# A change to a kernel

A Trainium2 kernel in raw Bass. Each change is traced through the code before it is run; then its result is given, and at the end why.

## The inputs

From the reference program:

~~~python
D_MODEL = 1024
BATCH = 1
SEQ = 256
DEPTH = 1
DEC_BATCH = 1
DEC_SEQ = 512
PAST_LEN = 128
GRID_W = 64
N_MEM = 256
ATT_HEADS = 8
ATT_KV_HEADS = 2
HEAD_DIM = 64
ATT_WIDTH = ATT_HEADS * HEAD_DIM
KV_WIDTH = ATT_KV_HEADS * HEAD_DIM
Q_BLOCK = 128
ROPE_THETA = 10000.0
ROPE_AXIS_DIM = HEAD_DIM // 2
CONV_WIDTH = D_MODEL - ATT_WIDTH
CONV_KSIZE = 31
MIX_WIDTH = ATT_WIDTH + CONV_WIDTH
IN_WIDTH = ATT_WIDTH + 2 * KV_WIDTH + 2 * CONV_WIDTH
MEM_HEADS = 4
MEM_HEAD_DIM = D_MODEL // MEM_HEADS
N_GROUPS = 4
EXPERTS_PER_GROUP = 8
N_EXPERTS = N_GROUPS * EXPERTS_PER_GROUP
TOP_K = 2
D_EXPERT = 256
LN_EPS = 1e-5
RMS_EPS = 1e-6
DEEPNORM_ALPHA = (2.0 * DEPTH) ** 0.25
DEEPNORM_BETA = (8.0 * DEPTH) ** -0.25
kernel_name = 'hybrid_bidir_encoder_gqa_conformer_hmoe'
~~~

The reference program's inputs, by name, type and shape:

~~~text
x_prompt: float32 [1, 256, 1024]
x_sample: float32 [1, 512, 1024]
mem_prompt: float32 [1, 256, 1024]
mem_sample: float32 [1, 256, 1024]
ln_in_g: float32 [1024]
ln_in_b: float32 [1024]
ln_mem_g: float32 [1024]
ln_mem_b: float32 [1024]
w_in: float32 [1, 1024, 1792]
q_norm_g: float32 [1, 64]
k_norm_g: float32 [1, 64]
conv_w: float32 [1, 31, 512]
conv_b: float32 [1, 512]
conv_ln_g: float32 [1, 512]
conv_ln_b: float32 [1, 512]
w_mix_out: float32 [1, 1024, 1024]
ln1_g: float32 [1, 1024]
ln1_b: float32 [1, 1024]
w_cq: float32 [1, 1024, 1024]
w_ck: float32 [1, 1024, 1024]
w_cv: float32 [1, 1024, 1024]
w_co: float32 [1, 1024, 1024]
ln2_g: float32 [1, 1024]
ln2_b: float32 [1, 1024]
w_router_g: float32 [1, 1024, 4]
b_router_g: float32 [1, 4]
w_router_e: float32 [1, 4, 1024, 8]
b_router_e: float32 [1, 4, 8]
w_e_gate: float32 [1, 32, 1024, 256]
w_e_up: float32 [1, 32, 1024, 256]
w_e_down: float32 [1, 32, 256, 1024]
ln3_g: float32 [1, 1024]
ln3_b: float32 [1, 1024]
~~~

## The kernel

This version passes the check below. Parts that the changes do not touch are left out, as marked.

~~~python
from contextlib import ExitStack
import concourse.bass as bass
from concourse import mybir
F32 = mybir.dt.float32
BF16 = mybir.dt.bfloat16
I32 = mybir.dt.int32
U32 = mybir.dt.uint32
ALU = mybir.AluOpType
ACT = mybir.ActivationFunctionType
AX = mybir.AxisListType
P = 128
D = 1024
KC = D // P
SEQS = ((0, 256), (256, 512))
T = sum(n for _, n in SEQS)
NT = T // P
TILES = [(s, i) for s, (t0, n) in enumerate(SEQS) for i in range(t0 // P, (t0 + n) // P)]
HEADS, KV_HEADS, HD = 8, 2, 64
PAIRS = HEADS // KV_HEADS
NQK = HEADS + KV_HEADS
CONV, TAPS = 512, 31
# ... lines 22 to 25 left out
CONV_AT = tuple(t0 + 2 * PAD * s for s, (t0, n) in enumerate(SEQS))
# ... lines 27 to 52 left out
def self_units():
    out, n = [], 0
    for s, (t0, length) in enumerate(SEQS):
# ... lines 56 to 61 left out
def cross_units():
    out, n = [], 0
    for s, (t0, length) in enumerate(SEQS):
# ... lines 65 to 72 left out
STEPS = len(SELF) // 2
GQ = 2 * P
QKT_AT = {3: (2, 3), 6: (4, 5)}
CK_AT = {0: (0, 1), 1: (2, 3)} | {k: (n + 4,) for n, k in enumerate((2, 3, 4, 5, 6, 7, 8, 10, 11, 13, 14, 15))}
MIX_AT = {18 + n: n for n in range(8)}
MEAN_AT, VAR_AT = 9, 12
SILU_AT = {VAR_AT + 3: (0, 1), VAR_AT + 4: (2, 3)}
TERMS = ("P1", "P2", "P6", "P7", "P4", "P5", "P3")
CQ_CHUNKS = KC // 2
# ... lines 82 to 87 stand in the diff
    blocks = [("pair", n, n + 1) for n in range(0, FIXED, 2)]
    ranks, pos = [], FIXED
    nxt = {"B": 0, "M": RANK_CAP.index(128), "P": RANK_CAP.index(64)}
    for what in MIX:
        if what == "P":
            blocks.append(("pair", pos, pos + 1))
        else:
            blocks += [("one", pos, half) for half in range(2 if what == "B" else 1)]
        for _ in range(2 if what == "P" else 1):
# ... lines 97 to 200 left out
def encoder(nc, x, mem, w_slabs, lnp, ln_cols, rope_cos, rope_sin, q_gain, k_gain, cpar_dram, w_router, b_router,
# ... lines 202 to 204 left out
    h2_dram = nc.dram_tensor("h2_rows", [T, D], F32).ap()
    pair_dram = nc.dram_tensor("pair_rows", [2 * T, D], F32).ap()
    table_dram = nc.dram_tensor("slot_table", [T * NE, 2], I32).ap()
    with ExitStack() as ctx:
        def sb(name, shape, dt=F32):
            return ctx.enter_context(nc.sbuf_tensor(name, shape, dt))
        def sem(name):
            return ctx.enter_context(nc.semaphore(name))
        ps = ctx.enter_context(nc.psum_tensor("ps", [P, 8, 512], F32))
        hres = sb("hres", [P, NT, D])
# ... lines 215 to 219 left out
        gb = sb("gb", [P, 2, D])
        memx = sb("memx", [P, 2 * D])
# ... lines 222 to 232 left out
        gb1 = early[:, 0:2 * D].rearrange("p (a d) -> p a d", a=2)
        sig = scr[:, 0:2 * T].rearrange("p (c t) -> p c t", c=2)
        gbf = gb[:, :, :].rearrange("p a d -> p (a d)")
        mT = [a.rearrange("p (k t) -> p k t", k=4) for a in (gbf, scr[:, 2 * T:2 * T + 2048])]
        o = 2 * T + 2048
        xgb = scr[:, o:o + 2 * D].rearrange("p (a d) -> p a d", a=2)
        cos_raw = scr[:, o + 2 * D:o + 2 * D + 128].rearrange("p (i d) -> p i d", i=4)
        sin_raw = scr[:, o + 2 * D + 128:o + 2 * D + 256].rearrange("p (i d) -> p i d", i=4)
# ... lines 241 to 243 left out
        rtmp = [memx[:, 640 * n:640 * (n + 1)].rearrange("p (h d) -> p h d", h=NQK) for n in range(2)]
# ... lines 245 to 249 left out
        cstd = memx[:, 0:T]
        part = memx[:, 1280:1280 + T]
# ... lines 252 to 254 left out
        mxS = {f"S{n + 1}": memx[:, 512 * n:512 * (n + 1)].rearrange("p (k t) -> p k t", k=4) for n in range(4)}
# ... lines 256 to 261 left out
        cvS = {name: a.rearrange("p (k t) -> p k t", k=4) for name, a in
               (("S1", cat[:, 4096:5120]), ("S2", cat[:, 5120:6144]), ("S3", memx[:, 0:1024]), ("S4", memx[:, 1024:2048]))}
# ... lines 264 to 270 left out
        coU = [memx[:, 1024 * a:1024 * a + 512] for a in range(CO_PAIRS)]
        coV = [memx[:, 1024 * a + 512:1024 * a + 1024] for a in range(CO_PAIRS)]
# ... lines 273 to 288 left out
        prob = [memx[:, 512 * n:512 * (n + 1)] for n in range(4)]
        mrow = [memx[:, D * n:D * (n + 1)] for n in range(2)]
# ... lines 291 to 294 left out
        xg = [hT[:, D * n:D * (n + 1)] for n in range(2)]
        xT = [hT[:, D * (2 + n):D * (3 + n)].rearrange("p (k t) -> p k t", k=KC) for n in range(2)]
        yo = [hT[:, D * (4 + n):D * (5 + n)] for n in range(2)]
        act_g = [memx[:, 256 * n:256 * (n + 1)] for n in range(2)]
        hid = [memx[:, 512 + 256 * n:512 + 256 * (n + 1)] for n in range(2)]
        hidT = [memx[:, 1024 + 256 * n:1024 + 256 * (n + 1)].rearrange("p (k t) -> p k t", k=2) for n in range(2)]
        prow = [(cat if n % 2 == 0 else scr)[:, D * (n // 2):D * (n // 2 + 1)] for n in range(2 * NT)]
        hot = [[hT[:, 4096 + 384 * n:4096 + 384 * (n + 1)].bitcast(BF16).rearrange("p (t r) -> p t r", t=NT)
                for n in (2 * m, 2 * m + 1)] for m in range(2)]
        ident = sb("ident", [P, P])
        ones = sb("ones", [P, P])
        ones_c = sb("ones_c", [P, P])
        before = sb("before", [P, P])
        ones_h = sb("ones_h", [P, P], BF16)
        before_h = sb("before_h", [P, P], BF16)
        qtab = sb("qtab", [P, 2, 4, HD])
        ktab = sb("ktab", [P, 2, 4, HD])
        qkg = sb("qkg", [P, 2, HD])
        lncol = sb("lncol", [P, 4, KC])
        cpar = sb("cpar", [P, CC, TAPS + 3])
        epsv = sb("epsv", [P, 2])
        stats = sb("stats", [P, 2, 2, 6])
# ... lines 317 to 322 stand in the diff
        nmax = sb("nmax", [P, 4])
        rsum = sb("rsum", [P, 4])
        rinv = sb("rinv", [P, 4])
        wr = sb("wr", [P, KC, NR])
        br = sb("br", [P, NR])[:, :]
        tvals = sb("tvals", [P, NT, 2, 2], I32)
        slots = sb("slots", [P, 2, NT], U32)
        tabs = sb("tabs", [P, 4, 2 * NE], U32)
        tab = sb("tab", [P, BLOCKS * NE * 2 + 2], I32)
        tinit = tab[:, 0:T * NE // P * 2]
        gidx = [sb(f"gidx{n}", [P, 1], U32) for n in range(2)]
        sidx = [sb(f"sidx{n}", [P, 1], U32) for n in range(2)]
# ... lines 335 to 340 stand in the diff
        def rv(*shape, of="early"):
            n, area = 1, areas[of]
            for k in shape:
                n *= k
            a = area[0][:, area[1]:area[1] + n]
            area[1] += n
            assert area[1] <= area[2]
            if len(shape) == 2:
                return a.rearrange("p (a b) -> p a b", a=shape[0])
# ... lines 350 to 358 left out
        both = rv(NT * NE // 2).bitcast(BF16).rearrange("p (t e) -> p t e", t=NT)
# ... lines 360 to 384 left out
        bank_full = [sem(f"bank_full{b}") for b in range(8)]
        bank_free = [sem(f"bank_free{b}") for b in range(8)]
        first_in = sem("first_in")
        slab_in = [sem(f"slab_in{n}") for n in range(3)]
        x_in = [sem(f"x_in{n}") for n in range(NT)]
        mem_in = [sem(f"mem_in{n}") for n in range(2)]
        gb_in, gb1_in, xgb_in, conv_in, small_in, rope_in = sem("gb_in"), sem("gb1_in"), sem("xgb_in"), sem("conv_in"), sem("small_in"), sem("rope_in")
        const_pool, const_ready = sem("const_pool"), sem("const_ready")
        ln_stats, ln_coef, ln_hat, ln_gain, ln_done = (sem(n) for n in
                                                       ("ln_stats", "ln_coef", "ln_hat", "ln_gain", "ln_done"))
        lncol_in, resid_done = sem("lncol_in"), sem("resid_done")
        dve_step, pool_step = sem("dve_step"), sem("pool_step")
        conv_done = sem("conv_done")
        rqk_ready = sem("rqk_ready")
        u_first, u_ready = sem("u_first"), sem("u_ready")
        mx_combined = sem("mx_combined")
        combined, cv_combined, co_combined = sem("combined"), sem("cv_combined"), sem("co_combined")
        qkv_raw, rot_ready = sem("qkv_raw"), sem("rot_ready")
        tabs_ready = sem("tabs_ready")
        conv_sq, conv_norm, conv_out = sem("conv_sq"), sem("conv_norm"), sem("conv_out")
        part_added, chan_sum, sq_halved, sq_sum = sem("part_added"), sem("chan_sum"), sem("sq_halved"), sem("sq_sum")
        max_ready, inv_ready, prob_ready = sem("max_ready"), sem("inv_ready"), sem("prob_ready")
        h2_stored, route_exp, route_const, route_dve = sem("h2_stored"), sem("route_exp"), sem("route_const"), sem("route_dve")
        table_init, slots_ready, table_done, tab_in = sem("table_init"), sem("slots_ready"), sem("table_done"), sem("tab_in")
        counts_in, ctl_ready = sem("counts_in"), sem("ctl_ready")
        wgu_in = [sem(f"wgu_in{n}") for n in range(GU_SLOTS)]
        wd_in = [sem(f"wd_in{n}") for n in range(D_SLOTS)]
        rows_in = [sem(f"rows_in{n}") for n in range(2)]
        rows_out = [sem(f"rows_out{n}") for n in range(2)]
        gidx_ready, sidx_ready, index_seen = sem("gidx_ready"), sem("sidx_ready"), sem("index_seen")
        rowsT_full, rowsT_a, rowsT_d = sem("rowsT_full"), sem("rowsT_a"), sem("rowsT_d")
        gu_full, silu_done, hid_ready, down_full, yo_a, yo_d = (
            sem(n) for n in ("gu_full", "silu_done", "hid_ready", "down_full", "yo_a", "yo_d"))
        hidT_full, hidT_done = sem("hidT_full"), sem("hidT_done")
        order_ready, ranked, scratch_done = sem("order_ready"), sem("ranked"), sem("scratch_done")
        low_ready = sem("low_ready")
# ... lines 421 to 426 stand in the diff
            b, n = place[key]
            eng.wait_ge(bank_full[b], n + 1)
            return ps[:, b, :]
        def was_read(eng, key):
            b, n = place[key]
            eng.wait_ge(bank_free[b], n + 1)
        def later(n):
            return not isinstance(n, int) or n >= 1
        def free(key):
# ... lines 436 to 450 left out
        LN_3 = [LN_2[-1] + 1 + i for i in range(NT)]
        SHORT = (LN_2[-1], LN_3[-1])
# ... lines 453 to 457 left out
        def dones(n):
            return n + 1 - len(FOLD)
        @block.sync
        def _(sp):
            def bcast(v):
                return v.rearrange("(a d) -> a d", a=1).to_broadcast([P, v.shape[0]])
            def load_gb(n):
                sp.dma_start(gb[:, 0, :], bcast(lnp[2 * n])).then_inc(gb_in, 16)
                sp.dma_start(gb[:, 1, :], bcast(lnp[2 * n + 1])).then_inc(gb_in, 16)
            def chunks(w, in_dram=False):
                return w.rearrange("(k p) c -> p k c", p=P) if in_dram else w.rearrange("p (k c) -> p k c", k=KC)
            def load_slab(n):
# ... lines 470 to 473 left out
                if slab_names[n] in ("mix0", "mix1"):
# ... lines 475 to 478 left out
                    sp.dma_start(dst[:, PAIRS:KC, :],
                                 w[512:D, :].rearrange("(k p) c -> p k c", p=P)).then_inc(slab_in[n % 3], 16)
                    return
                sp.dma_start(dst, w.rearrange("(k p) c -> p k c", p=P)).then_inc(slab_in[n % 3], 16)
            sp.dma_start(hres[:, 0, :], x[0:P, :]).then_inc(x_in[0], 16)
            sp.dma_start(hres[:, 1, :], x[P:2 * P, :]).then_inc(x_in[1], 16)
# ... lines 485 to 488 left out
            for i in range(2, NT):
                sp.dma_start(hres[:, i, :], x[i * P:(i + 1) * P, :]).then_inc(x_in[i], 16)
# ... lines 491 to 534 left out
            for i in range(NT):
# ... lines 536 to 539 left out
                sp.wait_ge(ln_done, dones(LN_2[i]))
                sp.dma_start(h2_dram[i * P:(i + 1) * P, :], hres[:, i, :]).then_inc(h2_stored, 16)
# ... lines 542 to 562 left out
                with sp.If(2 * i < n_over):
                    for b in range(2):
                        e = sp.value_load(ctl[0:1, bass.ds(1 + 2 * i + b, 1)], min_val=0, max_val=NE - 1)
                        sp.wait_ge(down_full, NSB + 2 * i)
                        load_gu(b, e)
                        load_d(b, e)
            sp.wait_ge(prow_used, 1)
            for i in range(NT):
                for k in range(2):
# ... lines 572 to 578 stand in the diff
            if n in LN_X:
                return hres[:, LN_X.index(n), :], None, None
            if n in LN_M:
                return mrow[LN_M.index(n) % 2], None, None
            if n in LN_1:
                return hres[:, LN_1.index(n), :], gb1[:, 0, :], gb1[:, 1, :]
            for ns in (LN_2, LN_3):
                if n in ns:
                    return hres[:, ns.index(n), :], gb[:, 0, :], gb[:, 1, :]
        def gb_wait(eng, n):
            if n in LN_1:
                eng.wait_ge(gb1_in, 32)
            else:
                eng.wait_ge(gb_in, 32 * (1 + [n in ns for ns in (LN_2, LN_3)].index(True)))
        def pool_coef(pool, n, link):
            pool.wait_ge(ln_stats, n + 1)
            if n - 2 in SHORT:
                pool.wait_ge(ln_done, dones(n - 2))
# ... lines 597 to 602 left out
        def pool_gain(pool, n):
            if n in SHORT or n in FOLD:
                return
            rows, g, _ = ln_rows(n)
            gb_wait(pool, n)
            pool.wait_ge(ln_hat, hats(n))
            nc.gpsimd.tensor_tensor(rows, rows, g, ALU.mult).then_inc(ln_gain, 1)
        def act_hat(act, n):
            if n in SHORT:
                return
            rows, _, _ = ln_rows(n)
            act.wait_ge(ln_coef, n + 1)
            nc.scalar.activation(rows, rows, ACT.Identity, bias=lnc[:, n % 2, 1:2],
                                 scale=lnc[:, n % 2, 0:1]).then_inc(ln_hat, 1)
        def dve_stats(dve, n, link):
            rows, _, _ = ln_rows(n)
            if n >= 2:
                dve.wait_ge(ln_coef, n - 1)
            for j in range(2):
                last = nc.vector.bn_stats(stats[:, n % 2, j, :], rows[:, 512 * j:512 * (j + 1)])
            link(last)
            nc.vector.bn_aggr(mv[:, n % 2, :], stats[:, n % 2, :, :]).then_inc(ln_stats, 1)
            if n in SHORT:
                dve.wait_ge(ln_stats, n + 1)
        def dve_bias(dve, n, link):
            rows, g, b = ln_rows(n)
            gb_wait(dve, n)
            if n in SHORT:
                link(nc.vector.scalar_tensor_tensor(out=rows, in0=rows, scalar=mv[:, n % 2, 0:1], in1=g,
                                                    op0=ALU.subtract, op1=ALU.mult))
                dve.wait_ge(ln_coef, n + 1)
                nc.vector.scalar_tensor_tensor(out=rows, in0=rows, scalar=lnc[:, n % 2, 0:1], in1=b,
                                               op0=ALU.mult, op1=ALU.add).then_inc(ln_done, 1)
                return
            dve.wait_ge(ln_gain, gains(n))
            nc.vector.tensor_tensor(rows, rows, b, ALU.add).then_inc(ln_done, 1)
        @block.gpsimd
        def _(pool):
            steps = [0]
            def link(ins):
                steps[0] += 1
                ins.then_inc(pool_step, 1)
                pool.wait_ge(pool_step, steps[0])
# ... lines 646 to 648 left out
            g.memset(ident[:, :], 0.0).then_inc(const_pool, 1)
            g.memset(ones_c[:, :], 1.0 / CONV).then_inc(const_pool, 1)
            g.memset(epsv[:, :], LN_EPS).then_inc(const_pool, 1)
            pool.wait_ge(const_pool, 4)
            g.affine_select(out=ident[:, :], in_=ident[:, :], compare_op=ALU.not_equal, fill=1.0, base=0,
# ... lines 654 to 660 left out
            def norms(ns, lag=1):
                for k, n in enumerate(ns):
                    pool_coef(pool, n, link)
                    if k >= lag:
                        pool_gain(pool, ns[k - lag])
                for n in ns[len(ns) - lag:]:
                    pool_gain(pool, n)
            def residual_rows(tiles):
                pool.wait_ge(xgb_in, 32)
                for i in tiles:
                    full(pool, ("hT", 0, i, 0))
                    full(pool, ("hT", 0, i, 1))
                    link(g.tensor_tensor(hres[:, i, :], hres[:, i, :], xgb[:, 0, :], ALU.mult))
                    g.tensor_tensor(hres[:, i, :], hres[:, i, :], xgb[:, 1, :], ALU.add).then_inc(resid_done, 1)
# ... lines 675 to 684 left out
            norms(LN_M[0:2])
            residual_rows(range(4, NT))
            pool.wait_ge(rope_in, 64)
            for tabx, gi in ((qtab, 0), (ktab, 1)):
# ... lines 689 to 693 left out
            norms(LN_M[2:MT])
# ... lines 695 to 705 left out
            for s, (t0, length) in enumerate(SEQS):
# ... lines 707 to 709 left out
            for s, (t0, length) in enumerate(SEQS):
# ... lines 711 to 720 left out
            norms(LN_1, lag=0)
# ... lines 722 to 748 left out
            norms(LN_2, lag=0)
# ... lines 750 to 807 left out
            with pool.If(n_over > 0):
# ... lines 809 to 819 left out
                with pool.Fori(0, LIST // 2) as i:
                    with pool.If(2 * i < n_over):
# ... lines 822 to 827 left out
                            pool.sem_inc(index_seen, 1)
                            rows_to(b)
                        for b in range(2):
                            g.tensor_copy(sidx[b][:, :], col(cs[b])[1]).then_inc(sidx_ready, 1)
                            pool.wait_ge(sidx_ready, NSB + 2 * i + b + 1)
                            pool.wait_ge(yo_a, NSB + 2 * i + b + 1)
                            pool.wait_ge(yo_d, NSB + 2 * i + b + 1)
                            pool.sem_inc(index_seen, 1)
                            rows_from(b)
# ... lines 837 to 843 stand in the diff
            def transposed_out(key, dst, n=4):
                bank = full(act, key)
                a.activation(dst, bank[:, 0:n * P].rearrange("p (k t) -> p k t", k=n), ACT.Copy)
            act.wait_ge(pool_step, 1)
            a.activation(rsum[:, 0:1], mhalf[:, 0:1], ACT.Sigmoid)
            act.wait_ge(const_ready, 1)
            def rows_T(layer, i):
                for j in range(2):
                    key = ("hT", layer, i, j)
                    bank = full(act, key)
                    dst = (catv if layer == 2 else hTv)[:, 4 * j:4 * j + 4, i * P:(i + 1) * P]
                    a.activation(dst, bank.rearrange("p (k t) -> p k t", k=4), ACT.Copy).then_inc(free(key), 1)
            def first_T(i):
# ... lines 857 to 859 left out
                for k in range(4):
                    last = a.activation(hTv[:, k, i * P:(i + 1) * P], bank[:, k * P:(k + 1) * P], ACT.Identity,
                                        bias=lncol[:, 1, k:k + 1], scale=lncol[:, 0, k:k + 1])
                last.then_inc(free(key), 1)
            def mem_T(i):
                act.wait_ge(lncol_in, 16)
                for j in range(2):
                    key = ("mT", i, j)
                    bank = full(act, key)
                    for k in range(4):
                        c = 4 * j + k
                        last = a.activation(mT[j][:, k, i * P:(i + 1) * P], bank[:, k * P:(k + 1) * P], ACT.Identity,
                                            bias=lncol[:, 3, c:c + 1], scale=lncol[:, 2, c:c + 1])
                    last.then_inc(free(key), 1)
            def gate(c, s):
# ... lines 875 to 877 left out
                a.activation(upad[:, c, u0:u0 + length], bank[:, 0:length], ACT.Copy).then_inc(free(("a", c, s)), 1)
# ... lines 879 to 882 left out
            act_hat(act, LN_X[0])
            act_hat(act, LN_X[1])
            first_T(0)
            first_T(1)
            for n in LN_X[2:]:
                act_hat(act, n)
# ... lines 889 to 892 left out
            act_hat(act, LN_M[0])
            act_hat(act, LN_M[1])
# ... lines 895 to 900 left out
            act_hat(act, LN_M[2])
            act_hat(act, LN_M[3])
# ... lines 903 to 906 left out
            def qk_T(i):
                for key, dst, n in ((("qT", i), qT[:, :, i * P:(i + 1) * P], 4), (("kT", i), kT[:, i * P:(i + 1) * P], 1)):
                    bank = full(act, key)
                    src = bank.rearrange("p (k t) -> p k t", k=4) if n == 4 else bank[:, 0:P]
                    a.activation(dst, src, ACT.Copy).then_inc(free(key), 1)
            act.wait_ge(tabs_ready, 1)
            act.wait_ge(resid_done, NT)
            for what, i in QKV_ORDER:
# ... lines 915 to 918 left out
                for h in range(n):
                    a.activation(squares[:, h * HD:(h + 1) * HD], bank[:, h * HD:(h + 1) * HD], ACT.Square,
                                 accum_out=ssq[:, i, h0 + h:h0 + h + 1])
                last = a.activation(r[:, h0 * HD:(h0 + n) * HD], bank[:, 0:n * HD], ACT.Copy)
# ... lines 923 to 926 left out
                a.activation(vtok[:, i, :], bank[:, P:2 * P], ACT.Copy).then_inc(free(("kv", i)), 1)
            def exps(kind, units, u0):
                done = []
                def head_out(n):
                    s, h = next((s, h) for m, s, h, _, _ in units if m == n)
                    t0, length = SEQS[s]
                    for j in range(2):
                        key = ("xO", n, j)
                        bank = full(act, key)
                        a.activation(hTv[:, 2 * h + j, t0:t0 + length], bank[:, 0:length],
                                     ACT.Copy).then_inc(free(key), 1)
                for u, (n, s, h, i, width) in enumerate(units):
# ... lines 939 to 946 left out
                    a.activation(prob[u % 4][:, 0:width], ps[:, place[key][0], 0:width], ACT.Exp,
                                 bias=nmax[:, u % 4:u % 4 + 1],
                                 accum_out=rsum[:, u % 4:u % 4 + 1]).then_inc(free(key), 1)
# ... lines 950 to 952 left out
            def group_out(g):
# ... lines 954 to 956 left out
                a.activation(catv[:, h, t0:t0 + GQ], bank[:, 0:GQ], ACT.Copy).then_inc(free(("sO", g)), 1)
            def self_exps(k):
                act.wait_ge(max_ready, k + 1)
                for u in (2 * k, 2 * k + 1):
# ... lines 961 to 964 left out
                    a.activation(sprob[u % 4][:, 0:width], ps[:, place[key][0], 0:width], ACT.Exp,
                                 bias=nmax[:, u % 4:u % 4 + 1],
                                 accum_out=rsum[:, u % 4:u % 4 + 1]).then_inc(free(key), 1)
            def self_turned(k):
# ... lines 969 to 973 left out
                a.activation(PTP[k // 2 % 2][:, 1, 0:m, i % 2 * P:(i % 2 + 1) * P],
                             bank[:, 0:width].rearrange("p (k t) -> p k t", k=m), ACT.Copy).then_inc(free(key), 1)
            qk_T(0)
            qk_T(1)
            for k in range(STEPS + 3):
# ... lines 979 to 986 left out
                for n in CK_AT.get(k, ()):
# ... lines 988 to 993 left out
                    a.activation(kmT[c], bank, ACT.Copy).then_inc(free(("ck", c)), 1)
                if k == MEAN_AT + 1:
                    for s, (t0, length) in enumerate(SEQS):
                        was_read(act, ("mean", s))
                        at = CONV_AT[s]
                        a.activation(convsq[:, :, t0:t0 + length], acc[:, :, at:at + length],
                                     ACT.Square).then_inc(conv_sq, 1)
                if k == VAR_AT:
                    for s in range(2):
                        full(act, ("var", s))
                    for s, (t0, length) in enumerate(SEQS):
                        bank = full(act, ("var", s))
                        a.activation(cstd[:, t0:t0 + length], bank[:, 0:length], ACT.Sqrt,
                                     bias=epsv[:, 0:1]).then_inc(free(("var", s)), 1)
                for c in SILU_AT.get(k, ()):
                    act.wait_ge(conv_norm, CC)
                    a.activation(catv[:, CC + c, :], normed[:, c, :], ACT.Silu, bias=cpar[:, c, TAPS + 2:TAPS + 3],
                                 scale=cpar[:, c, TAPS + 1:TAPS + 2]).then_inc(conv_out, 1)
            def mix_first(n):
                bank = full(act, ("mx", n, "P1"))
                a.activation(mxU[n], bank, ACT.Copy).then_inc(free(("mx", n, "P1")), 1)
            mix_first(0)
            act_hat(act, LN_1[0])
            act_hat(act, LN_1[1])
            mix_first(1)
            for i in (0, 2):
                rows_T(1, i)
                rows_T(1, i + 1)
                act_hat(act, LN_1[i + 2])
                act_hat(act, LN_1[i + 3])
            for i in range(MT // 2):
                bank = full(act, ("cv", "P1", i))
                a.activation(cv_out(0, 1, i), bank, ACT.Copy).then_inc(free(("cv", "P1", i)), 1)
            for i in range(MT, NT):
                rows_T(1, i)
            for c in range(CQ_CHUNKS):
                key = ("cq", "P1", c)
                bank = full(act, key)
                a.activation(cq_out(0, 1, c), bank[:, 0:TH], ACT.Copy, scale=MHD ** -0.5).then_inc(free(key), 1)
            exps("x", CROSS, STEPS)
            for a2 in range(CO_PAIRS):
                bank = full(act, ("co7", a2, "P1"))
                a.activation(coU[a2], bank, ACT.Copy).then_inc(free(("co7", a2, "P1")), 1)
            act_hat(act, LN_2[0])
            act_hat(act, LN_2[1])
            rows_T(2, 0)
            rows_T(2, 1)
            act_hat(act, LN_2[2])
            act_hat(act, LN_2[3])
            rows_T(2, 2)
            act_hat(act, LN_2[4])
# ... lines 1045 to 1047 left out
            for i in range(NT):
                was_read(act, ("hT", 2, i, 1))
                a.activation(hres[:, i, :], hres[:, i, :], ACT.Copy, scale=ALPHA).then_inc(scaled, 1)
# ... lines 1051 to 1054 left out
            def block_act_T(j, b):
                act.wait_ge(rowsT_full, j + 1)
                a.activation(xT[b][:, 0:4, :], ps[:, 4, :].rearrange("p (k t) -> p k t", k=4),
                             ACT.Copy).then_inc(rowsT_a, 1)
            def block_act(j, b):
# ... lines 1060 to 1062 left out
                a.activation(act_g[b], ps[:, b, 0:FE], ACT.Silu).then_inc(silu_done, 1)
            def block_act_out(j, b, uses):
# ... lines 1065 to 1067 left out
                a.activation(yo[b][:, 0:512], ps[:, 2, :], ACT.Copy).then_inc(yo_a, 1)
# ... lines 1069 to 1072 left out
                    block_act_T(m + 1, (m + 1) % 2)
                if m >= 1:
                    block_act_out(m - 1, (m - 1) % 2, (m - 1) // 2)
            block_act_out(NSB - 1, (NSB - 1) % 2, (NSB - 1) // 2)
            act.wait_ge(ctl_ready, 1)
            n_over = act.value_load(ctl[0:1, 0:1], min_val=0, max_val=LIST)
            with act.Fori(0, LIST // 2) as i:
                with act.If(2 * i < n_over):
                    for b in range(2):
# ... lines 1082 to 1089 stand in the diff
            steps = [0]
            def link(ins):
                steps[0] += 1
                ins.then_inc(dve_step, 1)
                dve.wait_ge(dve_step, steps[0])
            def x_stats(n):
                dve.wait_ge(x_in[n], 16)
                dve_stats(dve, n, link)
            def first_T(i):
# ... lines 1099 to 1113 left out
            def mem_rows(ns):
                for n in ns:
                    i = LN_M.index(n)
                    dve.wait_ge(mem_in[i % 2], 16 * (i // 2 + 1))
                    dve_stats(dve, n, link)
# ... lines 1119 to 1142 left out
            def rotate(i):
# ... lines 1144 to 1149 left out
                for tabx, h0, h1 in ((qtab, 0, HEADS), (ktab, HEADS, NQK)):
# ... lines 1151 to 1196 left out
            def softmax(kind, units, u0):
                def inverse(u):
                    was_read(dve, (kind + "S", u))
                    v.reciprocal(rinv[:, u % 4:u % 4 + 1], rsum[:, u % 4:u % 4 + 1]).then_inc(inv_ready, 1)
# ... lines 1201 to 1209 left out
                for u, (n, s, h, i, width) in enumerate(units):
# ... lines 1211 to 1224 left out
            def pair_max(k):
# ... lines 1226 to 1231 left out
                v.tensor_reduce(nmax[:, c:c + 2], ps[:, b:b + 2, 0:width], AX.X, ALU.max,
                                negate=True).then_inc(max_ready, 1)
            def pair_inverse(k):
# ... lines 1235 to 1237 left out
                v.reciprocal(rinv[:, c:c + 2], rsum[:, c:c + 2]).then_inc(inv_ready, 1)
# ... lines 1239 to 1246 left out
            def residual(key, i, j):
                bank = full(dve, key)
                rows = hres[:, i, 512 * j:512 * (j + 1)]
                return v.scalar_tensor_tensor(out=rows, in0=rows, scalar=ALPHA, in1=bank, op0=ALU.mult, op1=ALU.add)
            for k in range(STEPS + 3):
# ... lines 1252 to 1265 left out
                if k == MEAN_AT - 1:
                    dve.wait_ge(part_added, 4)
                    dve.wait_ge(conv_done, (CC + 1) * TAPS)
                    for s, (t0, length) in enumerate(SEQS):
# ... lines 1270 to 1272 left out
                if k == MEAN_AT + 1:
                    for s, (_, length) in enumerate(SEQS):
# ... lines 1275 to 1284 left out
                if k == VAR_AT + 1:
                    for s in range(2):
                        was_read(dve, ("var", s))
                    link(v.reciprocal(cstd, cstd))
                if k == VAR_AT + 2:
                    for s, (t0, length) in enumerate(SEQS):
# ... lines 1291 to 1296 left out
            def half_row(i, j):
                return hres[:, i, 512 * j:512 * (j + 1)]
# ... lines 1299 to 1347 left out
            dve_stats(dve, LN_1[0], link)
            dve_stats(dve, LN_1[1], link)
# ... lines 1350 to 1364 left out
            dve_bias(dve, LN_1[0], link)
            mix_term(0, "P7")
            dve_bias(dve, LN_1[1], link)
# ... lines 1368 to 1371 left out
            dve_stats(dve, LN_1[2], link)
            mix_term(0, "P3")
            mix_rows(1, 4)
            dve_stats(dve, LN_1[3], link)
            mix_term(1, "P6")
            mix_term(1, "P7")
            dve_bias(dve, LN_1[2], link)
            mix_term(1, "P4")
            dve_bias(dve, LN_1[3], link)
            mix_term(1, "P5")
            dve_stats(dve, LN_1[4], link)
            mix_term(1, "P3")
            dve_stats(dve, LN_1[5], link)
# ... lines 1385 to 1392 left out
            dve_bias(dve, LN_1[-2], link)
            dve_bias(dve, LN_1[-1], link)
# ... lines 1395 to 1501 left out
            dve_stats(dve, LN_2[0], link)
            term_sum(0, "P3")
            row_sums(1, 0)
            dve_stats(dve, LN_2[1], link)
            row_sums(1, 1)
            term_sum(1, "P2")
            dve_bias(dve, LN_2[0], link)
            term_sum(1, "P6")
            term_sum(1, "P7")
            dve_bias(dve, LN_2[1], link)
            term_sum(1, "P4")
            term_sum(1, "P5")
            dve_stats(dve, LN_2[2], link)
            term_sum(1, "P3")
            dve_stats(dve, LN_2[3], link)
            for k in range(2 * CO_PAIRS, NT):
                for j in range(2):
                    residual(("co", k, j), k, j).then_inc(free(("co", k, j)), 1)
                    if k == 4:
                        dve_bias(dve, LN_2[2 + j], link)
                    was_read(dve, ("co", k, j))
                dve_stats(dve, LN_2[k], link)
                if k == 4:
                    dve_bias(dve, LN_2[4], link)
            dve_bias(dve, LN_2[-1], link)
# ... lines 1527 to 1631 left out
            def late_weights():
                dve.wait_ge(route_exp, 2)
                link(v.tensor_reduce(gsum, gex, AX.X, ALU.add))
                link(v.reciprocal(pgrp, gsum))
                link(v.tensor_scalar(den, ev, 1.0, None, ALU.add))
                link(v.reciprocal(den, den))
                link(v.tensor_tensor(pw[:, 0, :], pgrp, den, ALU.mult))
                link(v.tensor_tensor(pw[:, 1, :], pw[:, 0, :], ev, ALU.mult))
# ... lines 1640 to 1645 left out
            def late_list():
# ... lines 1647 to 1650 left out
                l1 = lst[0:1, w:2 * w].rearrange("p (b j) -> p b j", j=LIST)
                link(v.tensor_tensor(lstb[0:1].rearrange("p (b j) -> p b j", j=LIST), l1,
                                     bcol[0:1].rearrange("p (b a) -> p b a", a=1).to_broadcast([1, BLOCKS, LIST]),
                                     ALU.mult))
                link(v.tensor_reduce(res[0:1, 0:1], lst[0:1, w:2 * w], AX.X, ALU.add))
                link(v.tensor_reduce(res[0:1, 1:1 + LIST], le, AX.X, ALU.add))
                link(v.tensor_reduce(res[0:1, 1 + LIST:1 + 2 * LIST], lstb[0:1].rearrange("p (b j) -> p j b", j=LIST),
                                     AX.X, ALU.add))
                link(v.scalar_tensor_tensor(out=res[0:1, 1 + LIST:1 + 2 * LIST], in0=res[0:1, 1 + LIST:1 + 2 * LIST],
# ... lines 1660 to 1665 stand in the diff
            def block_dve_hT(j, b):
                dve.wait_ge(hidT_full, j + 1)
                v.tensor_copy(hidT[b], ps[:, 6, 0:2 * P].rearrange("p (k t) -> p k t", k=2)).then_inc(hidT_done, 1)
            def block_dve(j, b):
                dve.wait_ge(silu_done, j + 1)
                v.tensor_tensor(hid[b], act_g[b], ps[:, b, FE:2 * FE], ALU.mult).then_inc(hid_ready, 1)
            def block_dve_out(j, b, uses):
                dve.wait_ge(down_full, j + 1)
                if later(uses):
                    dve.wait_ge(rows_out[b], 16 * uses)
                v.tensor_copy(yo[b][:, 512:1024], ps[:, 3, :]).then_inc(yo_d, 1)
# ... lines 1677 to 1696 left out
                with dve.If(2 * i < n_over):
                    for b in range(2):
                        block_dve_T(NSB + 2 * i + b, b)
                        block_dve(NSB + 2 * i + b, b)
                        block_dve_hT(NSB + 2 * i + b, b)
                        block_dve_out(NSB + 2 * i + b, b, NSB // 2 + i)
            def add_choice(k, c):
                dve.wait_ge(prow_in[2 * k + c], 16)
                if c == 1:
# ... lines 1706 to 1723 stand in the diff
            def claim(key):
                b, n = place[key]
                if n:
                    pe.wait_ge(bank_free[b], n)
                return ps[:, b, :]
            def done(key, last):
                last.then_inc(bank_full[place[key][0]], 1)
            def slab(name):
                w = w_slabs[slab_names.index(name)][1].shape[1]
# ... lines 1733 to 1738 left out
            def rows_T(layer, i, rows, n):
                if n in FOLD:
                    pe.wait_ge(ln_hat, hats(n))
                else:
                    pe.wait_ge(ln_done, dones(n))
                for j in range(2):
                    key = ("mT", i, j) if layer == "m" else ("hT", layer, i, j)
                    bank = claim(key)
                    for c in range(4):
                        last = t.transpose(bank[:, c * P:(c + 1) * P], rows[:, (4 * j + c) * P:(4 * j + c + 1) * P],
                                           ident[:, :])
# ... lines 1750 to 1756 left out
            def warm(times):
                for _ in range(times):
                    t.matmul(ps[:, 0, 0:P], ones[:, :], ones[:, :], start=True, stop=True)
# ... lines 1760 to 1762 left out
            for i in range(2):
                rows_T(0, i, hres[:, i, :], LN_X[i])
# ... lines 1765 to 1770 left out
            for i in range(2, NT):
                rows_T(0, i, hres[:, i, :], LN_X[i])
# ... lines 1773 to 1786 left out
            def qk_T(i):
                pe.wait_ge(rot_ready, i + 1)
                bank = claim(("qT", i))
                for c in range(PAIRS):
                    last = t.transpose(bank[:, c * P:(c + 1) * P], raw[i][:, c * P:(c + 1) * P], ident[:, :])
                done(("qT", i), last)
                bank = claim(("kT", i))
                last = t.transpose(bank[:, 0:P], raw[i][:, PAIRS * P:(PAIRS + 1) * P], ident[:, :])
# ... lines 1795 to 1801 left out
            def attention(kind, units, u0):
# ... lines 1803 to 1813 left out
                def turn(u):
# ... lines 1815 to 1817 left out
                    for k in range(width // P):
                        last = t.transpose(bank[:, k * P:(k + 1) * P], prob[u % 4][:, k * P:(k + 1) * P], ident[:, :])
                    done((kind + "T", u), last)
                def values(n):
# ... lines 1822 to 1829 left out
                    for j in range(2):
# ... lines 1831 to 1833 left out
                        for k in range(width // P):
                            out = ps[:, b, 0:length]
# ... lines 1836 to 1861 left out
            def self_turn(k):
                for u in (2 * k, 2 * k + 1):
# ... lines 1864 to 1866 left out
                    for c in range(width // P):
                        last = t.transpose(bank[:, c * P:(c + 1) * P], sprob[u % 4][:, c * P:(c + 1) * P], ident[:, :])
# ... lines 1869 to 1881 left out
            def memory_keys(n):
                c, half = divmod(n, 2)
                bank = claim(("ck", c)) if half == 0 else ps[:, place[("ck", c)][0], :]
# ... lines 1885 to 1890 left out
            def early_mix(n):
# ... lines 1892 to 1898 left out
                bank = claim(key) if half == 0 else ps[:, place[key][0], :]
# ... lines 1900 to 1903 left out
            def channel_mean(what):
                for s, (t0, length) in enumerate(SEQS):
                    if what == "mean":
                        pe.wait_ge(chan_sum, s + 1)
                        rows = part[:, t0:t0 + length]
                    else:
                        pe.wait_ge(sq_sum, 1)
                        rows = convsq[:, 0, t0:t0 + length]
                    bank = claim((what, s))
                    done((what, s), t.matmul(bank[:, 0:length], ones_c[:, :], rows, start=True, stop=True))
# ... lines 1914 to 1943 left out
            def mx_term(a, term, rows, w):
                bank, wk = claim(("mx", a, term)), w.rearrange("p (k c) -> p k c", k=4)
                for k in range(4):
                    last = t.matmul(bank, rows[:, k, :], wk[:, k, :], start=(k == 0), stop=(k == 3))
                done(("mx", a, term), last)
            def h1_T(i):
                rows_T(1, i, hres[:, i, :], LN_1[i])
# ... lines 1951 to 1974 left out
            def cv_term(term, rows, w):
                wk = w.rearrange("p (k c) -> p k c", k=4)
                for i in range(MT // 2):
                    bank = claim(("cv", term, i))
                    for k in range(4):
                        last = t.matmul(bank, rows[:, k, i * P:(i + 1) * P], wk[:, k, :], start=(k == 0), stop=(k == 3))
# ... lines 1981 to 1993 left out
            for i in range(MT, NT):
                rows_T(1, i, hres[:, i, :], LN_1[i])
# ... lines 1996 to 1998 left out
            def cq_term(term, w, rows):
                wk = w.rearrange("p (k c) -> p k c", k=4)
                for c in range(CQ_CHUNKS):
                    bank = claim(("cq", term, c))
                    for k in range(4):
                        last = t.matmul(bank[:, 0:TH], wk[:, k, c * P:(c + 1) * P], rows[:, k, :],
# ... lines 2005 to 2034 left out
            def co_term(a, term, rows, w):
                bank, wk = claim(("co7", a, term)), w.rearrange("p (k c) -> p k c", k=4)
                for k in range(4):
                    last = t.matmul(bank, rows[:, k, :], wk[:, k, :], start=(k == 0), stop=(k == 3))
                done(("co7", a, term), last)
            def h2_T(i):
                rows_T(2, i, hres[:, i, :], LN_2[i])
# ... lines 2042 to 2109 left out
            last = t.matmul(bank[:, 0:NE], capB[0:NE], ident[0:NE, 0:NE], start=True, stop=True)
# ... lines 2111 to 2113 left out
            def late_base():
                pe.wait_ge(counts_in, 1)
                last = t.matmul(ps[0:NE, 7, 0:1], before[0:NE, 0:NE], blocksc[0:NE], start=True, stop=True)
                done("base", last)
            def late_list():
# ... lines 2119 to 2121 left out
                t.matmul(ps[0:1, 7, 0:w], ecol[0:NE], hits, start=True, stop=True)
                last = t.matmul(ps[0:1, 7, w:2 * w], ones[0:NE, 0:1], hits, start=True, stop=True)
                done("list", last)
            def block_T(j, b, uses):
# ... lines 2126 to 2129 left out
                for c in range(KC):
                    last = t.transpose(ps[:, 4 + c // 4, c % 4 * P:(c % 4 + 1) * P], xg[b][:, c:D:KC],
                                       ident[:, :])
                last.then_inc(rowsT_full, 1)
            def gu_out(h0, h1, b):
                return ps[h0:h1, b, :].rearrange("p (m f) -> p m f", m=2)
            def gu_of(slot, k):
                return wgu[slot].rearrange("p (m k f) -> p m k f", m=2, k=KC)[:, :, k, :]
            def block_gu(j):
# ... lines 2139 to 2145 left out
                for k in range(KC):
                    if EXPERT_BLOCKS[j][0] == "pair":
                        for h, n in enumerate(experts_of(j)):
# ... lines 2149 to 2154 left out
            def block_hT(j, b):
# ... lines 2156 to 2158 left out
                for k in range(2):
                    last = t.transpose(ps[:, 6, k * P:(k + 1) * P], hid[b][:, k:FE:2], ident[:, :])
                last.then_inc(hidT_full, 1)
            def block_down(j):
# ... lines 2163 to 2170 left out
                for n in range(2):
                    for k in range(2):
                        for h, x in enumerate(experts_of(j)):
                            w = wd[x % D_SLOTS].rearrange("p (k f) -> p k f", k=2)
                            h0, h1 = (64 * h, 64 * h + 64) if pair else (0, P)
                            last = t.matmul(ps[h0:h1, 2 + n, :], hidT[b][:, k, h0:h1], w[:, k, n * 512:(n + 1) * 512],
# ... lines 2177 to 2195 left out
            with pe.Fori(0, LIST // 2) as i:
                with pe.If(2 * i < n_over):
                    for b in range(2):
# ... lines 2199 to 2206 left out
                        last.then_inc(gu_full, 1)
                        block_hT(j, b)
                        pe.wait_ge(hidT_done, j + 1)
                        pe.wait_ge(wd_in[b], 16 * (len(range(b, NE, D_SLOTS)) + i + 1))
                        pe.wait_ge(yo_a, j)
                        pe.wait_ge(yo_d, j)
                        w = wd[b].rearrange("p (k f) -> p k f", k=2)
                        for n in range(2):
                            for k in range(2):
# ... lines 2216 to 2221 stand in the diff
    t = np.arange(n)
    freq = (np.float32(10000.0) ** (-np.arange(0, 32, 2, dtype=np.float32) / np.float32(32))).astype(np.float32)
    ang = np.concatenate([(t // 64).astype(np.float32)[:, None] * freq,
                          (t % 64).astype(np.float32)[:, None] * freq], -1)
    return np.cos(ang).astype(np.float32), np.sin(ang).astype(np.float32)
def kernel(**inputs):
    import numpy as np
    import concourse.bacc as bacc
    from concourse.bass_utils import run_bass_kernel_spmd
    a = {k: np.asarray(v) for k, v in inputs.items()}
    cos, sin = rope_tables()
    arrays = {
# ... lines 2234 to 2241 left out
        "w_router": np.concatenate([a["w_router_g"][0], a["w_router_e"][0].transpose(1, 0, 2).reshape(D, NE)], 1)
# ... lines 2243 to 2248 left out
    arrays = {k: np.ascontiguousarray(v) for k, v in arrays.items()}
    nc = bacc.Bacc("TRN2", target_bir_lowering=False, num_devices=1)
    d = {k: nc.dram_tensor(k, v.shape, mybir.dt.from_np(v.dtype), kind="ExternalInput").ap() for k, v in arrays.items()}
    y = nc.dram_tensor("y", (T, D), F32, kind="ExternalOutput").ap()
# ... lines 2253 to 2258 left out
    return out[0:256].reshape(1, 256, D), out[256:768].reshape(1, 512, D)
~~~

## The check

Each version is built for the chip and then run in the instruction-level simulator with its race detector on. The run must end, and the outputs must be finite and agree with the reference within bounds. A version can fail by a data race, a semaphore race, a deadlock, NaN or inf, wrong values, a read of memory that it has not written, or a refusal by the build. The simulator fills memory that was never written with NaN and refuses most reads of bytes that still belong to an earlier tile.

## Change 1, to the kernel above

~~~diff
--- before.py
+++ after.py
@@ -82,6 +82,7 @@
 CO_PAIRS = 2
 MIX_TERMS = [(a, term) for a in range(2) for term in TERMS[:2]] + [(a, term) for a in range(2) for term in TERMS[2:]]
 WARM = 24
+FIN_SUM = {2: 4, 3: 0, 4: 6, 5: 2}
 CO_WEIGHTS_AT = {10: 0, 12: 1, 14: 2, 16: 3}
 TH = T // 2
 def expert_blocks():
@@ -317,6 +318,7 @@
         mv = sb("mv", [P, 2, 2])
         lnc = sb("lnc", [P, 2, 2])
         lnt = sb("lnt", [P, 1])
+        nmean, sqs, std, rstd = (sb(name, [P, NT]) for name in ("nmean", "sqs", "std", "rstd"))
         ssq = sb("ssq", [P, NT, NQK])
         rqk = sb("rqk", [P, NT, 2, NQK])
         mhalf = sb("mhalf", [P, NQK])
@@ -335,6 +337,8 @@
         ctl = sb("ctl", [1, 1 + 2 * LIST + NE], I32)
         pw = sb("pw", [P, 2, NT])
         mxU = [tabx[:, :, :, :].rearrange("p a b c -> p (a b c)") for tabx in (qtab, ktab)]
+        diag = {(k, c): (qtab, ktab)[c][:, :, :, :].rearrange("p a b c -> p (a b c)")[:, P * n:P * (n + 1)]
+                for n, k in enumerate(FIN_SUM) for c in range(2)}
         areas = {"early": [ring[:, 2, :], 0, SLOT], "late": [gb[:, :, :].rearrange("p a d -> p (a d)"), 0, 2 * D],
                  "fixed": [qtab[:, :, :, :].rearrange("p a b c -> p (a b c)"), 0, 512],
                  "fixed2": [ktab[:, :, :, :].rearrange("p a b c -> p (a b c)"), 0, 512]}
@@ -421,6 +425,9 @@
         hot_ready, tabs_done = sem("hot_ready"), sem("tabs_done")
         prow_in = [sem(f"prow_in{n}") for n in range(2 * NT)]
         summed = sem("summed")
+        diag_ready, fin_sum = sem("diag_ready"), sem("fin_sum")
+        fin_mean, fin_sq, fin_std, fin_centred, fin_out = (
+            sem(n) for n in ("fin_mean", "fin_sq", "fin_std", "fin_centred", "fin_out"))
         prow_used, y_out, scaled = sem("prow_used"), sem("y_out"), sem("scaled")
         block = ctx.enter_context(nc.Block())
         def full(eng, key):
@@ -572,7 +579,7 @@
                     n, r = 2 * i + k, k * T + i * P
                     sp.dma_start(prow[n], pair_dram[r:r + P, :]).then_inc(prow_in[n], 16)
             for i in range(NT):
-                sp.wait_ge(ln_done, dones(LN_3[i]))
+                sp.wait_ge(fin_out, i + 1)
                 sp.dma_start(y[i * P:(i + 1) * P, :], hres[:, i, :]).then_inc(y_out, 16)
             sp.wait_ge(y_out, 16 * NT)
         def ln_rows(n):
@@ -837,7 +844,6 @@
                         for b in range(2):
                             pool.wait_ge(rows_out[b], 16 * (NSB // 2 + 1 + i))
             pool.sem_inc(prow_used, 1)
-            norms(LN_3)
         @block.scalar
         def _(act):
             a = nc.scalar
@@ -1082,8 +1088,25 @@
                         block_act_T(NSB + 2 * i + b, b)
                         block_act(NSB + 2 * i + b, b)
                         block_act_out(NSB + 2 * i + b, b, NSB // 2 + i)
-            for n in LN_3:
-                act_hat(act, n)
+            a.activation(rsum[:, 0:1], epsv[:, 0:1], ACT.Sqrt)
+            def fin_stats(k):
+                if k in FIN_SUM:
+                    act.wait_ge(fin_sum, k - 1)
+                    rows = ps[:, FIN_SUM[k]:FIN_SUM[k] + 2, :]
+                else:
+                    act.wait_ge(summed, 2 * k + 2)
+                    rows = hres[:, k, :].rearrange("p (a d) -> p a d", a=2)
+                junk = memx[:, D * (k % 2):D * (k % 2 + 1)].rearrange("p (a d) -> p a d", a=2)
+                a.activation(junk, rows, ACT.Copy, scale=-1.0 / D,
+                             accum_out=nmean[:, k:k + 1]).then_inc(fin_mean, 1)
+                act.wait_ge(fin_mean, k + 1)
+                a.activation(junk, rows, ACT.Square, bias=nmean[:, k:k + 1],
+                             accum_out=sqs[:, k:k + 1]).then_inc(fin_sq, 1)
+                act.wait_ge(fin_sq, k + 1)
+                a.activation(std[:, k:k + 1], sqs[:, k:k + 1], ACT.Sqrt, bias=epsv[:, 0:1],
+                             scale=1.0 / D).then_inc(fin_std, 1)
+            for k in range(NT):
+                fin_stats(k)
         @block.vector
         def _(dve):
             v = nc.vector
@@ -1660,6 +1683,8 @@
                                             scalar=float(BLOCKS * NE), in1=res[0:1, 1:1 + LIST],
                                             op0=ALU.add, op1=ALU.add))
                 v.tensor_copy(ctl[:, 0:1 + 2 * LIST], res[0:1, :]).then_inc(ctl_ready, 1)
+                for (k, c), out in diag.items():
+                    v.tensor_scalar(out, ident[:, :], pw[:, c, k:k + 1], None, ALU.mult).then_inc(diag_ready, 1)
             def block_dve_T(j, b):
                 dve.wait_ge(rowsT_full, j + 1)
                 v.tensor_copy(xT[b][:, 4:8, :], ps[:, 5, :].rearrange("p (k t) -> p k t", k=4)).then_inc(rowsT_d, 1)
@@ -1706,18 +1731,30 @@
                     dve.wait_ge(summed, 2 * k + 1)
                 v.scalar_tensor_tensor(out=hres[:, k, :], in0=prow[2 * k + c], scalar=pw[:, c, k:k + 1],
                                        in1=hres[:, k, :], op0=ALU.mult, op1=ALU.add).then_inc(summed, 1)
+            def fin_centre(k):
+                dve.wait_ge(fin_mean, k + 1)
+                if k in FIN_SUM:
+                    dve.wait_ge(fin_sum, k - 1)
+                    rows = ps[:, FIN_SUM[k]:FIN_SUM[k] + 2, :].rearrange("p a d -> p (a d)")
+                else:
+                    dve.wait_ge(fin_sq, k + 1)
+                    rows = hres[:, k, :]
+                v.scalar_tensor_tensor(out=hres[:, k, :], in0=rows, scalar=nmean[:, k:k + 1], in1=gb[:, 0, :],
+                                       op0=ALU.add, op1=ALU.mult).then_inc(fin_centred, 1)
+            def fin_scale(k):
+                dve.wait_ge(fin_std, k + 1)
+                link(v.reciprocal(rstd[:, k:k + 1], std[:, k:k + 1]))
+                dve.wait_ge(fin_centred, k + 1)
+                v.scalar_tensor_tensor(out=hres[:, k, :], in0=hres[:, k, :], scalar=rstd[:, k:k + 1], in1=gb[:, 1, :],
+                                       op0=ALU.mult, op1=ALU.add).then_inc(fin_out, 1)
             dve.wait_ge(scaled, NT)
-            add_choice(0, 0)
-            for k, n in enumerate(LN_3):
+            for k in range(2):
+                add_choice(k, 0)
                 add_choice(k, 1)
-                if k + 1 < NT:
-                    add_choice(k + 1, 0)
-                dve.wait_ge(summed, 2 * k + 2)
-                dve_stats(dve, n, link)
-                if k >= 2:
-                    dve_bias(dve, LN_3[k - 2], link)
-            for n in LN_3[-2:]:
-                dve_bias(dve, n, link)
+            dve.wait_ge(gb_in, 64)
+            for k in range(NT):
+                fin_centre(k)
+                fin_scale(k)
         @block.tensor
         def _(pe):
             t = nc.tensor
@@ -2216,6 +2253,19 @@
                                 last = t.matmul(ps[:, 2 + n, :], hidT[b][:, k, :], w[:, k, n * 512:(n + 1) * 512],
                                                 start=(k == 0), stop=(k == 1))
                         last.then_inc(down_full, 1)
+            pe.wait_ge(prow_used, 1)
+            pe.wait_ge(scaled, NT)
+            pe.wait_ge(diag_ready, 2 * len(FIN_SUM))
+            for k, b in FIN_SUM.items():
+                for j in range(2):
+                    t.matmul(ps[:, b + j, :], ident[:, :], hres[:, k, 512 * j:512 * (j + 1)], start=True, stop=False)
+            for k, b in FIN_SUM.items():
+                for c in range(2):
+                    pe.wait_ge(prow_in[2 * k + c], 16)
+                    for j in range(2):
+                        last = t.matmul(ps[:, b + j, :], diag[k, c], prow[2 * k + c][:, 512 * j:512 * (j + 1)],
+                                        start=False, stop=(c == 1))
+                last.then_inc(fin_sum, 1)
 def rope_tables():
     import numpy as np
     n = max(length for _, length in SEQS)
~~~

### Trace

1. The hunks, in order.
 - `FIN_SUM = {2: 4, 3: 0, 4: 6, 5: 2}` maps row tiles 2 to 5 to PSUM bank pairs (4,5), (0,1), (6,7), (2,3).
 - New SBUF: `nmean, sqs, std, rstd`, each [128, 6] fp32.
 - `diag` is eight [128,128] views over `qtab` (c=0) and `ktab` (c=1).
 - Seven new semaphores: `diag_ready`, `fin_sum`, `fin_mean`, `fin_sq`, `fin_std`, `fin_centred`, `fin_out`.
 - Sync: the `y` store waits `fin_out` instead of `ln_done`.
 - Pool: `norms(LN_3)` goes.
 - ScalarE: the `act_hat` loop over `LN_3` becomes a Sqrt warm-up and `fin_stats(k)`, which writes `memx` halves.
 - VectorE: `diag` is built at the end of `late_list`; the LN_3 loop becomes `add_choice` for k=0,1, then `fin_centre` and `fin_scale` for all six.
 - TensorE: the sums for tiles 2 to 5 are accumulated in PSUM.

2. Space and slices. The four tensors add 4 × 6 × 4 = 96 bytes per partition before padding. `qtab` holds 2 × 4 × 64 = 512 columns per partition, and n = 0..3 gives slices 0:128 up to 384:512, so `diag` fits exactly. The printed semaphores, with the lists expanded, stay below the 256 on the core, of which some are reserved, for any modest `GU_SLOTS` and `D_SLOTS`.

3. Removed waits. `ln_done` for LN_3 was consumed by the `y` store, now on `fin_out`. The `ln_stats`, `ln_coef`, `ln_hat` and `ln_gain` increments of LN_3 lose producers and consumers together: pool `norms`, `act_hat`, `dve_stats`, `dve_bias`. No printed wait on an LN_3 value remains.

4. Do the diagonals overwrite live data? `mxU` use ends with the mix. The areas "fixed" and "fixed2" lie on the same bytes, and their `rv` allocations are left out. The `diag` writes follow `v.tensor_copy(ctl..., res[0:1, :])` on VectorE, at the end of the list work. The TensorE list matmuls precede `done("list", last)`. Nothing printed reads those areas later; the unseen lines give no finding. The operand `pw` is written under `link` in `late_weights`; the call order against `late_list` is left out.

5. TensorE sums. Are the banks free? `pe.wait_ge(prow_used, 1)` follows Pool's waits on `yo_a`, `yo_d` and `rows_out`, so block reads of banks 0 to 6 by ScalarE and VectorE are over. Bank 7 served "list", finished before `ctl_ready`. `pe.wait_ge(scaled, NT)` covers `hres`, and `diag_ready` 8 = 2 × 4 covers the diagonals.

6. Accumulation. Each bank gets one `start=True` matmul of `ident` and `hres`, then c=0 and c=1 with `start=False`. Each bank holds one 512-column group, so no second start clears it, and the interleaving is across banks. First trip k=2: banks 4 and 5, `prow[4]`, `prow[5]`, then `fin_sum` = 1. Middle k=3: banks 0 and 1, value 2. Last k=5: banks 2 and 3, `prow[10]`, `prow[11]`, value 4. The waits ask `k - 1` = 1, 2, 3, 4, which match. The result is hres + pw0·prow0 + pw1·prow1, as `add_choice` gives.

7. `add_choice` counts. k=0 leaves `summed` at 2, k=1 at 4; c=1 waits 1 and then 3. `fin_stats` waits `2 * k + 2` = 2 and 4. These agree.

8. `memx` reuse. Does junk overwrite `act_g`, `hid` or `hidT` still being read? `fin_stats(0)` waits `summed` 2, which follows `prow_in`, `prow_used` and every block's `down_full` and `yo_d`. The reads are over. Between k and k+2 the same half is reused on ScalarE itself, with `fin_sq` waited in between. This is closed.

9. ScalarE arithmetic. Copy with `scale=-1.0 / D` accumulates −mean; Square with that bias accumulates the squared deviations; Sqrt(sqs/D + eps) gives std. `fin_mean` and `fin_sq` waits separate producer and consumer. `epsv[:, 0:1]` is the operand already used by the "var" Sqrt.

10. VectorE arithmetic. (x − mean)·gamma, then times rstd plus beta; `gb_in` 64 is the LN_3 pair by `gb_wait`. `link` orders the reciprocal before its use, and `fin_centred` k+1 orders the in-place second pass. The store waits `fin_out` k+1. Only one tensor input is from PSUM, so the operand rule holds.

11. Tiles 0 and 1: `fin_centre` waits `dve.wait_ge(fin_sq, k + 1)` before overwriting `hres`, so ScalarE's Square read is over.

12. Tiles 2 to 5 take the other branch: `dve.wait_ge(fin_mean, k + 1)` and `dve.wait_ge(fin_sum, k - 1)`, without `fin_sq`. What does ScalarE do after `fin_mean`? It waits on `fin_mean` itself and issues `a.activation(junk, rows, ACT.Square, ...)` with `rows = ps[:, 4:6, :]` for k=2. VectorE's `scalar_tensor_tensor` reads the same `ps[:, 4:6, :]`. Both are released by the same increment, `fin_mean` = 3, and nothing orders one after the other.

13. Can something earlier keep them apart? For k=2 VectorE first runs `fin_scale(1)`, released by `fin_std` 2, the moment ScalarE may begin Copy of tile 2. Copy and Square are each about 1024 elements per lane on ScalarE; VectorE's one pass of `fin_scale(1)` is of similar length. Once `fin_sum` is up, `fin_centre(2)` therefore falls near the Square. For k=4 the same holds on banks 6 and 7. The overlap is likely, and no wait forbids it.

14. Does read against read matter? There is no data hazard: neither instruction writes PSUM. The Trainium skill's page "PSUM — Partial Sum Buffer" says otherwise for the bank: two engines on one bank and quadrant at once raise `PSUM_COLLISION`, ScalarE read with VectorE read included, and colliding readers mostly get wrong data. All 128 partitions are read, so all four quadrants coincide. Whether the simulator's detector applies the rule to two reads is not shown; it is the only open point.

15. Deadlock. TensorE needs `prow_used`, `scaled`, `diag_ready` and `prow_in`; none depends on `fin_*`. ScalarE depends on `summed` and `fin_sum`; VectorE on ScalarE's counts in the same ascending k. No cycle.

16. Weighing. Arithmetic, counts, bank reuse and buffer reuse close. What remains is step 12: unordered ScalarE and VectorE reads of one bank pair, a bank conflict by the Trainium skill. The second risk is the unseen content of "fixed" under `diag`. The forecast is a PSUM bank conflict, held with moderate confidence because the two accesses are both reads.

Verdict before the run: it fails with a data race (chance of passing: 45 in 100).

### Result

The version failed with a data race.

~~~text
PsumBankConflict: PSUM bank conflict (core 0): DVE READ(ps) and the earlier Activation READ(ps) both use PSUM bank 4, partitions 0-31, and nothing orders them: the earlier instruction is Activation instruction #441 and engine DVE is only synchronized with Activation instructions through #440.
Prior Instruction I-3701 : ACT Activation wait:S[fin_mean]>=3 out=[dt.float32@memx_set:[[2048, 128], [1, 1024]], dt.float32@sqs_set+2:[[6, 128], [1, 1]]] in=[dt.float32@ps_set+2048:[[4096, 128], [1, 1024]], dt.float32@nmean_set+2:[[6, 128], [1, 1]], 1, 0] func=ActivationFunctionType.Square  update:S[fin_sq]++1
Current Instruction I-5560 : DVE TensorScalarPtr wait:S[fin_sum]>=1 out=[dt.float32@hres_set+2048:[[6144, 128], [1, 1024]]] in=[dt.float32@ps_set+2048:[[4096, 128], [1, 1024]], dt.float32@nmean_set+2:[[6, 128], [1, 1]], dt.float32@gb_set:[[2048, 128], [1, 1024]]] op0=AluOpType.add reverse0=False op1=AluOpType.mult reverse1=False apply_transpose=False is_tensor_scalar_addr=False is_scalar_tensor_tensor=True is_tensor_tensor_scan=False negate_second_output=False  update:S[fin_centred]++1
~~~

## Trying a fix

Step 12 found it: prior I-3701 is the Square of `fin_stats(2)` on bank 4, released by `fin_mean` 3; current I-5560 is `fin_centre(2)`, which lacks a `fin_sq` wait. The message settles step 14: two reads conflict. Tiles 3 to 5 share the slip and the branch.

~~~diff
--- before.py
+++ after.py
@@ -1736,4 +1736,5 @@
                 if k in FIN_SUM:
                     dve.wait_ge(fin_sum, k - 1)
+                    dve.wait_ge(fin_sq, k + 1)
                     rows = ps[:, FIN_SUM[k]:FIN_SUM[k] + 2, :].rearrange("p a d -> p (a d)")
                 else:
~~~

Square carries the k+1st `fin_sq` increment, so VectorE now reads each bank pair only after ScalarE's two reads of it, for all four tiles. ScalarE waits on nothing VectorE does after `summed` 4, so no cycle appears. Other overlaps touch different bank pairs. The remaining risk is a later fault that the stop at tile 2 hid, such as wrong values; the traced arithmetic makes that unlikely. Chance of passing: 90 in 100.

The patched version passed the check.

The run confirms that order after ScalarE's second read closes the conflict for tiles 2 to 5; the patched version was not run on a chip. The patch cures the fault at its source. The `fin_mean` wait in `fin_centre` is now implied by `fin_sq`.

## Why change 1 failed

The deciding rule, that two engines in one PSUM bank and quadrant need an order even when both only read, is in the Trainium skill's page "PSUM — Partial Sum Buffer". Before the change the last norm read `hres` in SBUF, where it does not apply. On a chip an overlap would raise `PSUM_COLLISION`, and the skill says colliding readers mostly get wrong data; the overlap itself is not run on a chip.

The trace in hindsight. Step 12 decided it, and it holds: one `fin_mean` increment releases both engines' reads. Step 14's open point, whether the detector applies the rule to two reads, is settled by the first result.

Step 13's timing was an estimate, and the check did not need it, since the message rests on missing order.

Step 4 rested on left-out lines, the "fixed" areas under `diag` and the call order; the patched version keeps those lines and passes, which closes that doubt for the check only. Steps 5 and 8 relied partly on the semaphore chain through left-out block code, and the patched version keeps those lines too.

To carry over. When a change makes two engines use one PSUM bank and quadrant, check that waits order each access by one engine before or after each access by the other, even when both only read. Where one engine goes second, as VectorE does here, the increment it waits for must follow the other engine's last access before it, not an earlier one.
